# A change to a kernel

A Trainium2 kernel in raw Bass. Each change is traced through the code before it is run; then its result is given, and at the end why.

## The inputs

From the reference program:

~~~python
D_MODEL = 1024
BATCH = 1
SEQ = 256
DEPTH = 1
CHUNK = 64
N_MEM = 256
EPS = 1e-6
SB_HEADS = 8
SB_HEAD_DIM = 64
SB_WIDTH = SB_HEADS * SB_HEAD_DIM
SB_Q_BLOCK = 128
GDN_HEADS = 4
GDN_HEAD_DIM = 128
GDN_WIDTH = GDN_HEADS * GDN_HEAD_DIM
CONV_WIDTH = 4
X_HEADS = 4
X_HEAD_DIM = D_MODEL // X_HEADS
PEER_HEADS = 8
PEER_KEYS = 128
PEER_EXPERTS = PEER_KEYS * PEER_KEYS
PEER_TOPK = 16
PEER_QDIM = 256
PEER_TOKEN_BLOCK = 128
IN_SPLIT_SIZES = (SB_WIDTH, SB_WIDTH, SB_WIDTH, GDN_WIDTH, GDN_WIDTH, GDN_WIDTH, GDN_WIDTH,
                  GDN_HEADS, GDN_HEADS, D_MODEL, D_MODEL)
IN_COLS = 3 * SB_WIDTH + 4 * GDN_WIDTH + 2 * GDN_HEADS + 2 * D_MODEL
DEPTH_2 = 2
D_FF = 2816
NSA_HEADS = 8
NSA_KV_GROUPS = 2
HEAD_DIM = 64
NSA_WIDTH = NSA_HEADS * HEAD_DIM
KV_WIDTH = NSA_KV_GROUPS * HEAD_DIM
CMP_BLOCK = 32
CMP_STRIDE = 16
CMP_HIDDEN = 128
SLC_BLOCK = 64
RATIO = SLC_BLOCK // CMP_STRIDE
SLC_TOP_N = 16
WINDOW = 512
Q_BLOCK = 128
FORCE_BONUS = 1e4
CONV_K = 3
def setup_inputs(seed=0):
    out = dict(first_inputs(seed))
    for name, value in second_inputs(seed + 1).items():
        if name != "x":
            out[name + "_2"] = value
    return out
def setup_inputs(seed=0):
    import zlib
    import numpy as np
    out = dict(_drawn_inputs(seed))
    spreads = {}
    factors = {'g_cross': 3.41,
     'l0_cmp_pe_k_2': 8.0,
     'l1_ffn1_post_g_2': 2.889,
     'l1_w_dec1_2': 8.0,
     'l1_w_dec2_2': 8.0,
     'l1_k_k_2': 2.915,
     'l1_lnx_b_2': 5.228,
     'l1_ffn2_pre_g_2': 3.286,
     'l1_ffn2_post_g_2': 4.484}
    for name, (base, spread) in spreads.items():
        noise = np.random.default_rng([zlib.crc32(name.encode()), seed]).standard_normal(out[name].shape)
        drawn = base * np.exp(spread * noise) if base else spread * noise
        out[name] = __import__('jax').numpy.asarray(drawn.astype(out[name].dtype))
    for name, factor in factors.items():
        out[name] = (out[name] * factor).astype(out[name].dtype)
    return out
~~~

## The kernel

This version passes the check below. Parts that the changes do not touch are left out, as marked.

~~~python
from contextlib import ExitStack
import numpy as np
import concourse.bass as bass
from concourse import mybir
F32 = mybir.dt.float32
F32R = mybir.dt.float32r
U32 = mybir.dt.uint32
ACT = mybir.ActivationFunctionType
ALU = mybir.AluOpType
AX = mybir.AxisListType
P = 128
D = 1024
T = 256
KT = D // P
TB = T // P
# ... lines 16 to 45 left out
CONST_TILES = ["ones", "identity", "head_ones", "upto", "neg_suffix", "neg_ones", "strict", "level0"] + [f"inner{i}" for i in (1, 3, 5)]
# ... lines 47 to 72 left out
def const_tiles():
    s, t = np.arange(P)[:, None], np.arange(P)[None, :]
    tiles = {
        "ones": np.ones((P, P)), "identity": s == t, "head_ones": s // 64 == t // 64,
        "upto": s <= t, "neg_suffix": -1.0 * (s >= t), "neg_ones": -np.ones((P, P)),
# ... lines 78 to 86 left out
    for tb in range(TB):
# ... lines 88 to 99 left out
class Signals:
    def __init__(self, bank):
        self.bank, self.names = bank, {}
    def __getitem__(self, name):
        if name not in self.names:
            self.names[name] = self.bank[len(self.names)]
# ... lines 106 to 113 left out
        self.engine, self.semaphore, self.count = engine, semaphore, 0
    def did(self, instruction):
        instruction.then_inc(self.semaphore, 1)
        self.count += 1
    def settle(self):
        self.engine.wait_ge(self.semaphore, self.count)
class Weights:
    def __init__(self, nc, ctx, dram):
        sb = lambda name, slots, dtype: ctx.enter_context(nc.sbuf_tensor(name, [P, slots, CHUNK], dtype))
# ... lines 123 to 183 left out
class Kernel:
    def __init__(self, nc, ctx, dram):
        self.nc, self.ctx, self.dram = nc, ctx, dram
        self.banks = [[ctx.enter_context(nc.semaphore(f"stage{b}_{i}")) for i in range(56)]
# ... lines 188 to 194 left out
        self.ps = ctx.enter_context(nc.psum_tensor("ps", [P, 8, 512], F32))
        self.consts = self.sbuf(ctx, "consts", len(CONST_ROWS), P)
        self.columns = self.sbuf(ctx, "columns", N_COLUMNS)
        self.x = self.sbuf(ctx, "x_residual", KT, T)
        self.xn = self.sbuf(ctx, "x_normed", KT, T)
        self.late_scale = self.sbuf(ctx, "late_scale", T)
        self.token_scale = self.sbuf(ctx, "token_scale", TB)
    def sbuf(self, ctx, name, *shape, dtype=F32):
        self.tensors += 1
        return ctx.enter_context(self.nc.sbuf_tensor(f"{name}_{self.tensors}", [P, *shape], dtype))
    def pair(self, ctx, name, *shape):
        return Pair(self.sbuf(ctx, f"{name}_high", *shape, dtype=F32R), self.sbuf(ctx, f"{name}_low", *shape, dtype=F32R))
    def const(self, name):
        return self.consts[:, CONST_ROWS.index(name), :]
    def column(self, name, tile):
        at, _ = COLUMN_AT[name]
        return self.columns[:, at + tile:at + tile + 1]
    def eps(self, times=1):
        return self.const("misc")[:, EPS_AT[times]:EPS_AT[times] + 1]
# ... lines 214 to 217 left out
    def stage(self):
        signals = Signals(self.banks[self.stage_number % 2])
# ... lines 220 to 224 left out
        sp.sem_clear(s)
def over(ap, n):
    return ap.unsqueeze(1).broadcast_to([ap.shape[0], n, ap.shape[1]])
# ... lines 228 to 235 stand in the diff
                sp.dma_start(k.consts[:, 0:2, :], k.dram["consts"][:, 0:2, :]).then_inc(S["ones_loaded"], 16)
                sp.dma_start(k.consts[:, MISC, :], k.dram["consts"][:, MISC, :]).then_inc(S["misc_loaded"], 16)
                sp.dma_start(k.columns[:, :], k.dram["columns"]).then_inc(S["columns_loaded"], 16)
# ... lines 239 to 243 left out
            def _(act):
# ... lines 245 to 248 left out
                    act.activation(squares[:, 2 * q:2 * q + 2, :], k.x[:, 2 * q:2 * q + 2, :], ACT.Square)\
                       .then_inc(S["squares_ready"], 1)
                act.wait_ge(S["ones_loaded"], 16)
# ... lines 252 to 258 stand in the diff
            def _(pe):
# ... lines 260 to 268 stand in the diff
                for q in range(1, 4):
                    v.wait_ge(S["squares_ready"], q + 1)
                    own.settle()
                    own.did(v.tensor_tensor(squares[:, 0:2, :], squares[:, 0:2, :], squares[:, 2 * q:2 * q + 2, :], ALU.add))
# ... lines 273 to 284 stand in the diff
    def first(self, q):
        late = self.k.xn[:, 2 * q:2 * q + 2, :]
        self.own.did(self.v.tensor_tensor(late, late, over(self.k.late_scale[:, :], 2), ALU.mult))
    def second(self, q):
        pair = slice(2 * q, 2 * q + 2)
        self.own.settle()
        return self.v.tensor_tensor(self.k.x[:, pair, :], self.k.x[:, pair, :], self.k.xn[:, pair, :], ALU.add)
class FinalGain:
    def __init__(self, k, v, gain):
        self.k, self.v, self.gain = k, v, gain
    def tile(self, t):
        return self.v.tensor_scalar(self.k.xn[:, t, :], self.k.x[:, t, :], self.k.column(self.gain, t), None, ALU.mult)
# ... lines 297 to 301 left out
    tiles, count = k.w.arrived(pe, width), CHUNK // width
# ... lines 303 to 306 left out
        for tb in range(TB):
# ... lines 308 to 310 left out
def feature_tiles(k, pe, bank, moving, tiles):
    for t in range(KT):
        last = product(pe, k.ps[:, bank, 0:T], tiles[:, t, :], moving[:, t, :], start=t == 0, stop=t == KT - 1)
    last.then_inc(k.w.used, 1)
def project_residual(k, parts, gain, after, tokens=None, make=None):
    S, stale = k.stage()
    first = k.w.taken + (make.chunks if make else 0)
    base = 4 if make else 0
    with ExitStack() as ctx:
        squares, root = k.sbuf(ctx, "squares", KT, T), k.sbuf(ctx, "root", TB)
        table_load = k.sbuf(ctx, "table_load", 1)
        with k.nc.Block() as block:
# ... lines 323 to 329 left out
            def _(act):
                if make:
                    make.scalar(act, S)
                act.activation(table_load[:, :], k.const("ones")[:, 0:1], ACT.Sqrt)
                for i in range(KT):
# ... lines 335 to 338 left out
                    act.activation(after.high[:, i, :], k.x[:, i, :], ACT.Copy, scale=k.column(gain, i))\
                       .then_inc(S["high_ready"], 1)
                    if tokens is not None:
                        act.activation(tokens[:, i, :], k.x[:, i, :], ACT.Copy, scale=k.column(gain, i))
                act.wait_ge(S["sums_ready"], 1)
                act.activation(root[:, :], k.ps[:, 4 - base, 0:TB], ACT.Sqrt, bias=k.eps(), scale=1.0 / D)\
                   .then_inc(S["root_ready"], 1)
            @block.tensor
            def _(pe):
# ... lines 348 to 362 left out
                keep_warm(k, pe, 3, base + 1)
                pe.wait_ge(S["most_added"], 1)
                pe.wait_ge(S["squares_ready"], KT)
                for tb in range(TB):
                    for t in (0, KT - 1):
                        last = pe.matmul(k.ps[:, 4 - base, tb:tb + 1], squares[:, t, P * tb:P * tb + P], k.const("ones")[:, 0:1],
                                         start=t == 0, stop=t > 0)
                last.then_inc(S["sums_ready"], 1)
                keep_warm(k, pe, 1, base + 1)
            @block.vector
            def _(v):
# ... lines 374 to 376 left out
                def behind(i):
# ... lines 378 to 386 left out
                    v.scalar_tensor_tensor(after.low[:, i, :], k.x[:, i, :], k.column(gain, i),
# ... lines 388 to 397 left out
                v.reciprocal(k.token_scale[:, :], root[:, :])
class NsaHeads:
# ... lines 400 to 406 left out
    def __init__(self, k, ctx, m):
        sb = lambda name, *shape: k.sbuf(ctx, name, *shape)
        self.k, self.m = k, m
        self.first = k.w.taken
        self.squares, self.scale = sb("squares", KT, T), sb("inverse_rms", 2, T)
        self.by_token, self.table_load = sb("inverse_rms_tokens", TB), sb("table_load", 1)
# ... lines 413 to 423 left out
        h, tb = self.items[i]
# ... lines 425 to 440 left out
    def tensor(self, pe, S):
# ... lines 442 to 496 left out
        def transposes(i):
# ... lines 498 to 501 left out
            for b in range(2):
                for c in range(tb + 1):
                    last = pe.transpose(k.ps[:, 4 + i % 2, P * (2 * b + c):P * (2 * b + c) + P],
                                        self.p[:, i % self.RING, T * b + P * c:T * b + P * c + P], k.const("identity"))
# ... lines 506 to 545 left out
        keep_warm(k, pe, 12, 5)
        for i in range(self.N):
# ... lines 548 to 550 left out
            if i == self.BEHIND:
                keep_warm(k, pe, 4, 1)
                pe.wait_ge(S["cmp_probs_ready"], 1)
                for n in range(TB * NSA_GROUPS):
                    last = pe.transpose(k.ps[:, 2, P * n:P * n + P],
                                        self.c[:, NSA_REP * n:NSA_REP * n + NSA_REP, :].rearrange("p j n -> p (j n)"),
                                        k.const("identity"))
# ... lines 558 to 562 left out
    def scalar(self, act, S):
# ... lines 564 to 578 left out
        act.wait_ge(front["sum_ready"], 1)
# ... lines 580 to 629 left out
    def vector(self, v, S, own):
# ... lines 631 to 655 left out
        def inverses(i):
            v.wait_ge(S["totals"], i + 1)
            v.reciprocal(total[:, i, :], total[:, i, :]).then_inc(S["inverses"], 1)
# ... lines 659 to 686 left out
        def compressed_gated():
# ... lines 688 to 692 left out
            own.did(v.reciprocal(c_total[:, :], c_total[:, :]))
# ... lines 694 to 716 left out
        for t in range(KT):
            last = v.tensor_scalar(m["w_g"][:, t, :], m["w_g"][:, t, :], k.column(self.gain, t), None, ALU.mult)
# ... lines 719 to 722 left out
        own.did(v.reciprocal(self.scale[:, 1, :], self.scale[:, 0, :]))
        own.settle()
        by_column = self.scale[:, 1, :]
        for tb in range(TB):
            v.tensor_tensor_reduce(out=self.scale[:, 0, P * tb:P * tb + P], in0=self.scale[:, 1, P * tb:P * tb + P],
                                   in1=k.const("identity"), scale=1.0, scalar=0.0, op0=ALU.mult, op1=ALU.add,
# ... lines 729 to 790 left out
class RwkvNorm:
# ... lines 792 to 794 left out
    def __init__(self, k, ctx, m, parts):
        self.k, self.m, self.parts = k, m, parts
        sb = lambda name, *shape: k.sbuf(ctx, name, *shape)
        self.squares, self.spread = sb("head_squares", KT, T), sb("spread", RW_HEADS, RW_DIM)
# ... lines 799 to 803 left out
    def bank(self, q):
        return self.k.ps[:, q, :].rearrange("p (k n) -> p k n", k=2)
    def tensor(self, pe, S):
        k, y = self.k, self.k.xn
# ... lines 808 to 825 left out
    def scalar(self, act, S):
        k, m, y, norm = self.k, self.m, self.k.xn, self.norm
        for q in range(4):
            pair = slice(2 * q, 2 * q + 2)
            act.wait_ge(S["centred"], q + 1)
            act.activation(self.squares[:, pair, :], self.bank(q), ACT.Square).then_inc(S["head_squares"], 1)
        act.wait_ge(S["square_sums"], 1)
        act.activation(norm[0:RW_HEADS, 0, :], k.ps[0:RW_HEADS, 4, 0:T], ACT.Sqrt, bias=k.eps(640)[0:RW_HEADS, :],
                       scale=1.0 / RW_DIM).then_inc(S["head_roots"], 1)
        for t in range(KT):
            act.activation(m["bonus"][:, t, :], m["bonus"][:, t, :], ACT.Identity, bias=k.column("l1_lnx_b_2", t))\
# ... lines 837 to 841 left out
    def vector(self, v, S, own):
        k, m, y, norm = self.k, self.m, self.k.xn, self.norm
        v.scalar_tensor_tensor(self.centre[:, :], k.const("head_ones"), -1.0 / RW_DIM, k.const("identity"),
# ... lines 845 to 848 left out
        v.reciprocal(norm[0:RW_HEADS, 1, :], norm[0:RW_HEADS, 0, :]).then_inc(S["inverses"], 1)
        def scaled(q):
            v.wait_ge(S["spread_out"], q + 1)
            for t in (2 * q, 2 * q + 1):
                own.did(v.tensor_scalar(y[:, t, :], self.bank(q)[:, t % 2, :], k.column("l1_lnx_g_2", t), None, ALU.mult))
            own.settle()
            pair = slice(2 * q, 2 * q + 2)
            v.tensor_tensor(y[:, pair, :], y[:, pair, :], self.bank(4 + q), ALU.mult).then_inc(S["scaled"], 1)
# ... lines 857 to 877 left out
        low(2)
        gated(3)
        low(3)
def project_late(k, gain, parts, make, banks=(0, 1, 2, 3), sum_bank=4):
# ... lines 882 to 889 stand in the diff
                clear(sp, stale)
                make.load(sp, S)
                k.w.load_ahead(sp, first, KT - 1)
            @block.scalar
            def _(act):
                if make.roots_first:
                    act.activation(table_load[:, :], k.const("ones")[:, 0:1], ACT.Sqrt)
                make.scalar(act, S)
                if not make.roots_first:
                    act.activation(table_load[:, :], k.const("ones")[:, 0:1], ACT.Sqrt)
                k.w.round_high(act, first)
                for i in range(KT):
                    act.wait_ge(k.w.used, first + i + 1)
                    act.activation(squares[:, i, :], k.ps[:, banks[i % 4], 0:T], ACT.Square).then_inc(S["squares_ready"], 1)
# ... lines 904 to 910 stand in the diff
                make.tensor(pe, S)
                first_three = [k.w.arrived(pe) for _ in range(3)]
                for n, t in enumerate(make.order):
                    pe.wait_ge(S["parts_ready"], make.ready(n))
                    for i, tiles in enumerate(first_three):
                        last = product(pe, k.ps[:, banks[i], 0:T], tiles[:, t, :], parts[:, t, :],
                                       start=n == 0, stop=n == KT - 1)
                        if n == KT - 1:
                            last.then_inc(k.w.used, 1)
                for i in range(3, KT):
                    if i >= 4:
# ... lines 922 to 932 stand in the diff
                make.vector(v, S, own)
                k.w.split_low(v, first)
                for i in range(KT):
                    v.wait_ge(S["squares_ready"], i + 1)
                    v.tensor_scalar(k.xn[:, i, :], k.ps[:, banks[i % 4], 0:T], k.column(gain, i), None, ALU.mult)\
# ... lines 938 to 942 left out
                            own.did(ins)
                        else:
                            ins.then_inc(S["most_added"], 1)
# ... lines 946 to 952 stand in the diff
    CONV, QK, COPIED, Z, ALL = 12, 20, 24, 28, 44
    BA_BEFORE, BA_CHUNKS = 4, 4
    BA_LAST = BA_BEFORE + BA_CHUNKS - 1
# ... lines 956 to 963 left out
    with k.nc.Block() as block:
# ... lines 965 to 972 left out
        def _(pe):
            first_three = [k.w.arrived(pe) for _ in range(3)]
            for t in range(KT):
                pe.wait_ge(S["parts_ready"], t + 1)
                for bank, tiles in enumerate(first_three):
                    last = product(pe, k.ps[:, bank, 0:T], tiles[:, t, :], m["parts"][:, t, :], start=t == 0,
# ... lines 979 to 981 left out
            for i in range(3, ALL):
                if i == MEM_SUM:
                    pe.wait_ge(S["mem_added"], 3)
                    pe.matmul(k.ps[:, 7, 0:T], k.const("ones"), sq[:, 0, :], start=True, stop=True)\
                      .then_inc(S["mem_sum"], 1)
                if BA_BEFORE <= i <= BA_LAST:
                    pe.wait_ge(S["small_loaded"], 32)
                    tb, half = (i - BA_BEFORE) // 2, (i - BA_BEFORE) % 2
                    for t in range(4 * half, 4 * half + 4):
                        last = pe.matmul(k.ps[:, 6, 8 * tb:8 * tb + 8], k.xn[:, t, P * tb:P * tb + P],
# ... lines 992 to 1003 left out
                if i == SUMS_AFTER:
# ... lines 1005 to 1008 left out
                    for t in range(KT):
                        pe.matmul(norm_bank(t), k.const("ones"), sq[:, t, :], start=True, stop=True)\
                          .then_inc(S["sums"], 1)
        @block.vector
        def _(v):
# ... lines 1014 to 1025 left out
            def convolve(i):
                own.settle()
                for j in range(CONV_TAPS):
# ... lines 1029 to 1031 left out
                    x, g = m["conv_in"][:, tile, j:j + T], k.column("gdn_conv", CONV_TAPS * tile + j)
# ... lines 1033 to 1041 left out
            def normalise(i):
# ... lines 1043 to 1050 left out
                if 0 <= t < KT:
                    v.wait_ge(S["roots"], 1)
                    own.did(v.reciprocal(sq[:, t, :], sq[:, t, :]))
# ... lines 1054 to 1056 left out
            def mem_norm(i):
                if i == MEM_SCALE:
                    v.wait_ge(S["mem_root"], 1)
                    own.did(v.reciprocal(mem_scale[:, 1, :], mem_scale[:, 0, :]))
                t = i - MEM_TILES
                if 0 <= t < KT:
                    if t == 0:
                        own.settle()
                    v.scalar_tensor_tensor(mem[:, t, :], mem[:, t, :], k.column("g_mem", t), mem_scale[:, 1, :],
# ... lines 1066 to 1072 left out
            def normed(t):
                v.scalar_tensor_tensor(k.xn[:, t, :], k.x[:, t, :], k.column("g_mix", t), k.late_scale[:, :],
                                       ALU.mult, ALU.mult).then_inc(S["normed"], 1)
            normed(0)
            for t in range(KT):
# ... lines 1078 to 1080 left out
                v.tensor_tensor(m["parts"].low[:, t, :], k.xn[:, t, :], m["parts"].high[:, t, :].bitcast(F32),
# ... lines 1082 to 1103 left out
        def _(act):
            a = m["decay"]
            for t in range(KT):
                act.wait_ge(S["normed"], t + 1)
                act.activation(m["parts"].high[:, t, :], k.xn[:, t, :], ACT.Copy).then_inc(S["high_ready"], 1)
            k.w.round_high(act, first)
            for i in range(COPIED):
# ... lines 1111 to 1120 left out
                if i == MEM_SUM:
                    act.wait_ge(S["mem_sum"], 1)
                    act.activation(mem_scale[:, 0, :], k.ps[:, 7, 0:T], ACT.Sqrt, bias=k.eps(), scale=1.0 / D)\
# ... lines 1124 to 1129 left out
                if i == BA_LAST + 1:
# ... lines 1131 to 1135 left out
                    act.activation(a[:, 2], a[:, 2], ACT.Ln, bias=1.0).then_inc(S["softplus_log"], 1)
# ... lines 1137 to 1150 left out
            for i in range(Z, ALL):
# ... lines 1152 to 1155 left out
                if i == SUMS_AFTER + 1:
                    act.wait_ge(S["eps_added"], KT)
                    act.activation(sq[:, :, :], sq[:, :, :], ACT.Sqrt).then_inc(S["roots"], 1)
# ... lines 1159 to 1166 left out
def stick_breaking(k, m):
    S, stale = k.stage()
    H, SEG, SKEW = SB_HEADS, 3 * P, 3
    first = k.w.taken
    with ExitStack() as ctx:
        z = k.sbuf(ctx, "z_scaled", H, SEG)
        w = k.sbuf(ctx, "softplus", H, SEG)
        a = m["conv_in"][:, :, :].rearrange("p c n -> p (c n)")[:, 0:H * SEG].rearrange("p (h n) -> p h n", h=H)
        mask = k.sbuf(ctx, "segment_mask", SEG)
        table_load = k.sbuf(ctx, "table_load", 1)
        def half(h):
            return slice(64 * (h % 2), 64 * (h % 2) + 64)
        with k.nc.Block() as block:
# ... lines 1180 to 1184 left out
            def _(pe):
# ... lines 1186 to 1202 left out
                keep_warm(k, pe, 8, 6)
# ... lines 1204 to 1219 left out
            def _(act):
# ... lines 1221 to 1223 left out
                act.activation(table_load[:, :], k.const("ones")[:, 0:1], ACT.Exp)
# ... lines 1225 to 1228 left out
                for h in range(H):
                    act.wait_ge(S["exps"], h + 1)
                    act.activation(w[:, h, :], w[:, h, :], ACT.Ln, bias=1.0).then_inc(S["log_ready"], 1)
# ... lines 1232 to 1335 left out
    for bank in (1, 4):
        own.did(v.memset(k.ps[:, bank:bank + 2, 0:64 * size], 0.0))
    own.settle()
def level0(k, v, own, S, lt, u, g):
# ... lines 1340 to 1343 left out
    v.tensor_tensor(u[:, g, :, :], u[:, g, :, :], over(k.const("identity"), size), ALU.add).then_inc(S["level0"], 1)
def invert_vector(k, v, S, x, u, pc, groups, negative=False):
# ... lines 1346 to 1374 left out
def gdn_chunks(k, m):
    S, stale = k.stage()
    H = GDN_HEADS
    q, kk, vv = (lambda h: m["qkv"][:, h, :]), (lambda h: m["qkv"][:, 4 + h, :]), (lambda h: m["qkv"][:, 8 + h, :])
    with ExitStack() as ctx:
        sb = lambda name, *shape: k.sbuf(ctx, name, *shape)
# ... lines 1381 to 1385 left out
        tail, bias = sb("exp_to_end_columns", 2, H), sb("not_upto", P)
# ... lines 1387 to 1508 left out
                        v.tensor_scalar(wide_g[:, tb, h, :], k.const("ones"), m["decay"][:, 1, tb, h:h + 1],
                                        None, ALU.mult)
                        last = v.tensor_scalar(wide_b[:, tb, h, :], k.const("ones"),
                                               m["beta"][:, tb, h:h + 1], None, ALU.mult)
# ... lines 1513 to 1561 left out
class MergedBranches:
# ... lines 1563 to 1565 left out
        sb, H = (lambda name, *shape: k.sbuf(ctx, name, *shape)), GDN_HEADS
        self.part, self.squares = sb("gated", 2, 2, T), sb("head_squares", H, T)
        self.norm, self.spread, self.select = sb("norms", 2, T), sb("spread", H, P), sb("select", 2 * H - 1)
        self.table_load = sb("table_load", 1)
# ... lines 1570 to 1577 left out
        for i, tiles in enumerate(first_three):
# ... lines 1579 to 1608 left out
    def vector(self, v, S, own):
        k, m, o, H, merged, first = self.k, self.m, self.m["o_gdn"], GDN_HEADS, self.merged, self.first
        bank = lambda i: k.ps[:, i % 4, :].rearrange("p (b n) -> p b n", b=2)
        gates = m["gates"][:, :, :].rearrange("p (b i) n -> p b i n", b=2)
        own.did(v.memset(self.select[:, :], 0.0))
        own.did(v.tensor_copy(self.spread[0:H, :, :], k.const("identity")[0:H, 0:H].unsqueeze(2).broadcast_to([H, H, P])))
# ... lines 1615 to 1617 left out
        v.reciprocal(self.norm[0:H, 1, :], self.norm[0:H, 0, :]).then_inc(S["inverses"], 1)
# ... lines 1619 to 1647 left out
        for i in range(KT):
# ... lines 1649 to 1651 left out
            v.tensor_tensor(self.part[:, i % 2, :, :], gates[:, :, i, :], bank(i), ALU.mult).then_inc(S["tile_gated"], 1)
# ... lines 1653 to 1659 left out
    def scalar(self, act, S):
# ... lines 1661 to 1673 left out
        for i in range(KT):
            k.w.round_high(act, first + min(i + 2, KT))
            act.wait_ge(S["tile_merged"], i + 1)
            act.activation(self.merged.high[:, i, :], k.xn[:, i, :], ACT.Copy).then_inc(S["merged_high"], 1)
def token_mixer(k, mem, mem_parts, parts):
    with ExitStack() as ctx:
        sb = lambda name, *shape: k.sbuf(ctx, name, *shape)
# ... lines 1681 to 1699 left out
class CrossHeads:
# ... lines 1701 to 1706 left out
        self.table_load = k.sbuf(ctx, "table_load", 1)
# ... lines 1708 to 1801 left out
    def vector(self, v, S, own):
# ... lines 1803 to 1809 left out
        def probs(i):
            v.wait_ge(S["exps_ready"], i + 1)
            v.reciprocal(total[:, i:i + 1], total[:, i:i + 1]).then_inc(S["inverses"], 1)
# ... lines 1813 to 1869 left out
        sb = lambda name, *shape, dtype=F32: k.sbuf(ctx, name, *shape, dtype=dtype)
# ... lines 1871 to 1882 left out
def peer_experts(k, ctx, parts):
    S, stale = k.stage()
# ... lines 1885 to 1889 left out
    sb = lambda name, *shape, dtype=F32: k.sbuf(ctx, name, *shape, dtype=dtype)
# ... lines 1891 to 1901 left out
    with k.nc.Block() as block:
# ... lines 1903 to 1912 left out
        def _(pe):
# ... lines 1914 to 1921 left out
            for n in range(N):
# ... lines 1923 to 1929 left out
                if n == 2:
                    for i in range(4):
                        for t in range(4):
                            last = pe.transpose(k.ps[:, 4 + i, P * t:P * t + P],
                                                k.xn[:, 4 * (i % 2) + t, P * (i // 2):P * (i // 2) + P],
                                                k.const("identity"))
                        last.then_inc(S["transposed"], 1)
            key_scores(N - 1)
            def total_to_features(tb):
                for half in range(2):
                    pe.wait_ge(S["totals_out"], 2 * tb + half + 1)
                    for t in range(4):
                        at = P * (4 * half + t)
                        last = pe.transpose(k.ps[:, 4 + 2 * tb + half, P * t:P * t + P], totals[:, tb, at:at + P],
                                            k.const("identity"))
                    last.then_inc(S["features_ready"], 1)
            pe.wait_ge(S["scores_out"], N)
            for i in range(SLOTS_ALL):
# ... lines 1948 to 1951 left out
                pe.wait_ge(S["diagonals"], i + 1)
# ... lines 1953 to 1961 left out
            for tb in range(TB):
                for half in range(2):
                    pe.wait_ge(S["x_squares"], 2 * tb + half + 1)
                    for t in range(4 * half, 4 * half + 4):
                        pe.matmul(k.ps[:, X_SUM, P * tb:P * tb + P], k.const("ones"), x_squares[:, t, tb, :],
                                  start=t == 0, stop=t == KT - 1)
        @block.scalar
        def _(act):
# ... lines 1970 to 2005 left out
            for g, group in enumerate(groups):
# ... lines 2007 to 2022 left out
                for n in group:
# ... lines 2024 to 2026 left out
                    act.activation(diagonal[:, n % DIAGONALS, :], k.const("identity"), ACT.Copy, scale=weights[:, n:n + 1])\
                       .then_inc(S["diagonals"], 1)
# ... lines 2029 to 2053 left out
        def _(v):
# ... lines 2055 to 2093 left out
            def gates_of(j):
                v.wait_ge(S["gate_exps"], j + 1)
                own.did(v.reciprocal(route.total[:, j, :], route.total[:, j, :]))
# ... lines 2097 to 2136 left out
def late_parts_tensor(k, pe, S, parts, squares, sum_bank, warm=6):
    keep_warm(k, pe, warm, 3)
    first_three = [k.w.arrived(pe) for _ in range(3)]
    def sums(q):
        pe.wait_ge(S["squares_ready"], q + 1)
        for t in (2 * q, 2 * q + 1):
            last = pe.matmul(k.ps[:, sum_bank, 0:T], k.const("ones"), squares[:, t, :], start=t == 0, stop=t == KT - 1)
        return last
    for t in range(KT):
        if t in (2, 4, 6):
            sums(t // 2 - 1)
        if t == 6:
            sums(3).then_inc(S["sum_ready"], 1)
        pe.wait_ge(S["parts_ready"], t + 1)
        for bank, tiles in enumerate(first_three):
            last = product(pe, k.ps[:, bank, 0:T], tiles[:, t, :], parts[:, t, :], start=t == 0, stop=t == KT - 1)
            if t == KT - 1:
                last.then_inc(k.w.used, 1)
def late_parts_scalar(k, act, S, src, gain, parts, squares):
    for q in range(4):
        act.wait_ge(S["x_ready"], q + 1)
        for t in (2 * q, 2 * q + 1):
            act.activation(parts.high[:, t, :], src[:, t, :], ACT.Copy, scale=k.column(gain, t)).then_inc(S["high_ready"], 1)
        act.activation(squares[:, 2 * q:2 * q + 2, :], src[:, 2 * q:2 * q + 2, :], ACT.Square).then_inc(S["squares_ready"], 1)
def late_parts_vector(k, v, S, src, gain, parts, update):
    update.first(0)
    update.second(0).then_inc(S["x_ready"], 1)
    for q in range(4):
        if q < 3:
            update.first(q + 1)
        for t in (2 * q, 2 * q + 1):
            v.wait_ge(S["high_ready"], t + 1)
            v.scalar_tensor_tensor(parts.low[:, t, :], src[:, t, :], k.column(gain, t), parts.high[:, t, :].bitcast(F32),
# ... lines 2170 to 2172 left out
def ffn(k, name, final=None):
    S, stale = k.stage()
    first = k.w.taken
    pre, post = f"{name}_pre_g_2", f"{name}_post_g_2"
    def up_done(f):
        return first + 2 * (f + 1) + max(f - 1, 0)
    with ExitStack() as ctx:
        sb = lambda name, *shape: k.sbuf(ctx, name, *shape)
# ... lines 2181 to 2187 stand in the diff
        acc = k.ps[:, 4:8, :].rearrange("p b (two n) -> p (b two) n", two=2)
        with k.nc.Block() as block:
            @block.sync
            def _(sp):
                clear(sp, stale)
# ... lines 2193 to 2203 stand in the diff
                    moving = h_parts[:, f % 2, :]
                    for o in range(KT):
                        for n, (w, m) in enumerate(((tiles.high, moving.high), (tiles.high, moving.low),
                                                    (tiles.low, moving.high))):
                            last = pe.matmul(acc[:, o, :], w[:, o, :], m, start=f == n == 0 and o % 2 == 0,
                                             stop=f == FT - 1 and n == 2, skip_group_check=True)
# ... lines 2210 to 2213 left out
                for f in range(1, FT):
                    if f >= 2:
                        pe.wait_ge(S["hidden_ready"], f - 1)
                    for b in range(2):
                        if f > 1 or b:
                            feature_tiles(k, pe, 2 * (f % 2) + b, x_parts, k.w.arrived(pe))
# ... lines 2220 to 2229 stand in the diff
                if final:
                    act.activation(own_scale[:, 0, :], k.ps[:, X_SUM, 0:T], ACT.Sqrt, bias=k.eps(), scale=1.0 / D)\
                       .then_inc(S["own_root"], 1)
                k.w.round_high(act, first)
                if final:
                    act.wait_ge(S["mean_ready"], 1)
                    act.activation(scale[:, 0, :], scale[:, 1, :], ACT.Sqrt).then_inc(S["root_ready"], 1)
                else:
                    act.wait_ge(S["sum_ready"], 1)
                    act.activation(scale[:, 0, :], k.ps[:, 4, 0:T], ACT.Sqrt, bias=k.eps(), scale=1.0 / D)\
                       .then_inc(S["root_ready"], 1)
                act.activation(table_load[:, :], k.const("ones")[:, 0:1], ACT.Silu)
                k.w.round_high(act, first + 1)
                for f in range(FT):
                    act.wait_ge(S["gate_scaled"], f + 1)
                    act.activation(gate[:, f % 2, :], gate[:, f % 2, :], ACT.Silu).then_inc(S["gate_ready"], 1)
                    if f == FT - 1:
                        act.activation(table_load[:, :], k.const("ones")[:, 0:1], ACT.Sqrt)
                    k.w.round_high(act, up_done(f + 1) if f + 1 < FT else first + 3 * FT - 1)
                for b in range(4):
                    if b < 3:
                        act.wait_ge(S["pairs_done"], b + 1)
                    else:
                        act.wait_ge(k.w.used, first + 3 * FT)
                    act.activation(squares[:, 2 * b:2 * b + 2, :], acc[:, 2 * b:2 * b + 2, :], ACT.Square)\
# ... lines 2255 to 2266 stand in the diff
                own = Steps(v, S["vector_steps"])
                late_parts_vector(k, v, S, src, pre, x_parts, FinalGain(k, v, final) if final else LateBranch(k, v, own))
                if final:
                    v.wait_ge(S["own_root"], 1)
                    own.did(v.tensor_scalar(scale[:, 0, :], k.ps[:, X_SUM, 0:T], EPS / D, EPS * EPS, ALU.mult, ALU.add))
                k.w.split_low(v, first)
                if final:
                    own.settle()
                    v.wait_ge(S["sum_ready"], 1)
                    v.scalar_tensor_tensor(scale[:, 1, :], k.ps[:, 4, 0:T], 1.0 / D, scale[:, 0, :], ALU.mult, ALU.add)\
                     .then_inc(S["mean_ready"], 1)
                v.wait_ge(S["root_ready"], 1)
                own.did(v.reciprocal(scale[:, 1, :], scale[:, 0, :]))
                own.settle()
                for f in range(FT):
# ... lines 2282 to 2304 left out
                    if final and f == 1:
                        v.wait_ge(S["own_root"], 1)
                        v.reciprocal(own_scale[:, 1, :], own_scale[:, 0, :]).then_inc(S["own_scale"], 1)
# ... lines 2308 to 2310 left out
                own.settle()
                v.wait_ge(S["squares_ready"], 7)
                own.did(v.tensor_tensor(squares[:, 0:2, :], squares[:, 0:2, :], squares[:, 4:6, :], ALU.add))
                own.settle()
# ... lines 2315 to 2324 stand in the diff
                    pool.wait_ge(S["own_scale"], 1)
                    for q in range(4):
                        pair = slice(2 * q, 2 * q + 2)
                        pool.tensor_tensor(k.x[:, pair, :], k.xn[:, pair, :], over(own_scale[:, 1, :], 2), ALU.mult)\
                            .then_inc(S["x_scaled"], 1)
def nsa_mixer(k):
    with ExitStack() as ctx:
        sb = lambda name, *shape: k.sbuf(ctx, name, *shape)
# ... lines 2333 to 2337 left out
        project_late(k, "l0_mix_post_g_2", m["parts"], NsaHeads(k, ctx, m), banks=(6, 7, 2, 3))
def short_conv(k, v, own, m, z, copied, step):
# ... lines 2340 to 2344 left out
    elif step <= CONV2_TAPS:
        tap = step - 1
        own.settle()
        for i in range(4):
            w, x, y = k.column("l0_conv_w_2", CONV2_TAPS * i + tap), z[:, i, tap:tap + T], o[:, 4 + i, :]
            if tap == 0:
                own.did(v.tensor_scalar(y, x, w, k.column("l0_conv_b_2", i), ALU.mult, ALU.add))
# ... lines 2352 to 2357 left out
def rwkv_mixer(k):
    with ExitStack() as ctx:
        sb = lambda name, *shape: k.sbuf(ctx, name, *shape)
        m = {"v_tok": sb("v_tok", TB, D), "g": sb("rwkv_g", KT, T), "bonus": sb("bonus", KT, T),
             "ar": sb("a_and_r", KT, TB, 2, P), "bk": sb("b_and_k", 2, KT, T), "carry": sb("carry", KT)}
        m |= {"a": m["bk"][:, 0, :, :], "k": m["bk"][:, 1, :, :], "r": m["ar"][:, :, :, 1, :]}
        with ExitStack() as early:
            eb = lambda name, *shape: k.sbuf(early, name, *shape)
# ... lines 2366 to 2371 left out
        with ExitStack() as late:
            parts = k.pair(late, "moving", KT, T)
            project_late(k, "l1_mix_post_g_2", parts, RwkvNorm(k, late, m, parts), banks=(0, 1, 4, 5), sum_bank=2)
def make_spread(k, v, spread):
    return v.tensor_copy(spread[0:RW_HEADS, :, :], k.const("identity")[0:RW_HEADS, 0:RW_HEADS].unsqueeze(2)
                         .broadcast_to([RW_HEADS, RW_HEADS, RW_DIM]))
def rwkv_project(k, m):
    S, stale = k.stage()
# ... lines 2380 to 2390 left out
    with ExitStack() as ctx:
        sb = lambda name, *shape: k.sbuf(ctx, name, *shape)
        h = sb("h_shifted", KT, T + 1)
        down = [sb("w_dec1", KT, LORA), sb("w_g1", KT, GATE_LORA), sb("w_a1", KT, LORA)]
        w_dec_a, w_g = sb("w_dec2_a2", D), sb("w_g2", D)
# ... lines 2396 to 2402 left out
        root, scale = hidden[:, 0, :], hidden[:, 1, :]
        norm, inverse_norm = hidden[0:H2, 0, :], hidden[0:H2, 1, :]
        squares = down[0][:, :, :].rearrange("p k n -> p (k n)").rearrange("p (i n) -> p i n", i=2)
        rk = w_dec_a[:, :].rearrange("p (i n) -> p i n", i=4)
        spread = w_g[:, :].rearrange("p (h n) -> p h n", n=RW_DIM)
        delta = run = inverse = k.xn
        spare = k.late_scale[:, 0:5 * KT].rearrange("p (c k) -> p c k", k=KT)
# ... lines 2410 to 2413 left out
        two = lambda bank: k.ps[:, bank, :].rearrange("p (k n) -> p k n", k=2)
        moving = lambda c: mix[c // KT % 2]
        with k.nc.Block() as block:
# ... lines 2417 to 2424 left out
            def _(pe):
# ... lines 2426 to 2471 left out
                def values_by_tokens(q):
                    pe.wait_ge(S["bonus_made"], q + 1)
                    for tb in range(TB):
                        for t in (2 * q, 2 * q + 1):
                            at = T * tb + P * (t % 2)
                            last = pe.transpose(k.ps[:, 4 + q, at:at + P], m["v"][:, t, P * tb:P * tb + P],
                                                k.const("identity"))
                    last.then_inc(S["values_turned"], 1)
                for t in range(KT):
                    pe.wait_ge(S["squares_ready"], t // 2 + 1)
                    last = pe.matmul(k.ps[:, 7, 0:T], k.const("ones"), branch_squares[:, t, :], start=t == 0, stop=t == KT - 1)
                last.then_inc(S["sum_ready"], 1)
                keep_warm(k, pe, 12, 6)
# ... lines 2485 to 2517 left out
                for i, src in enumerate((m["a"], m["k"])):
                    if i:
                        pe.wait_ge(S["k_done"], 1)
                    for half in range(2):
                        for t in range(4):
                            last = pe.transpose(k.ps[:, 2 * i + half, P * t:P * t + P], src[:, 4 * half + t, 0:P],
                                                k.const("identity"))
# ... lines 2525 to 2527 left out
            def _(act):
# ... lines 2529 to 2534 left out
                act.wait_ge(S["sum_ready"], 1)
                act.activation(root, k.ps[:, 7, 0:T], ACT.Sqrt, bias=k.eps(), scale=1.0 / D).then_inc(S["root_ready"], 1)
# ... lines 2537 to 2544 left out
                def head_root(half):
                    act.wait_ge(S["norms"], half + 1)
                    act.activation(norm, norm, ACT.Sqrt).then_inc(S["roots"], 1)
                def lora_out(n):
                    for t in range(KT):
                        act.wait_ge(S["lora_ready"], KT * n + t + 1)
                        src = k.ps[:, 4 + (KT * n + t) % 3, 0:T]
                        if n == 0:
                            ins = act.activation(m["sig"][:, t, :], src, ACT.Sigmoid, bias=k.column("l1_w0_2", t))
                        elif n == 2:
                            ins = act.activation(m["a"][:, t, :], src, ACT.Sigmoid, bias=k.column("l1_a0_2", t))
# ... lines 2556 to 2561 left out
                for c in range(END):
# ... lines 2563 to 2585 left out
                    if c in (11, 12):
# ... lines 2587 to 2590 left out
                        for t in range(4 * (c - 11), 4 * (c - 11) + 4):
                            act.activation(gate[:, t, :], m["a"][:, t, :], ACT.Identity, scale=k.column("l1_k_a_2", t),
                                           bias=ungated[:, t:t + 1]).then_inc(S["gate_ready"], 1)
# ... lines 2594 to 2613 left out
            def _(v):
# ... lines 2615 to 2647 left out
                            own.did(v.tensor_tensor_scan(run[:, t, b], k.const("ones"), m["sig"][:, t, b], 0.0,
                                                         ALU.mult, ALU.add))
# ... lines 2650 to 2680 left out
                def inverses(half):
                    v.wait_ge(S["roots"], half + 1)
                    if half:
                        v.wait_ge(S["spread_out"], 2)
                    v.reciprocal(inverse_norm, norm).then_inc(S["inverses"], 1)
# ... lines 2686 to 2731 left out
                v.wait_ge(S["sum_ready"], 1)
# ... lines 2733 to 2811 left out
        sb = lambda name, *shape: k.sbuf(ctx, name, *shape)
# ... lines 2813 to 2819 left out
        for tb in range(TB):
            rwkv_chunk(k, m, tb)
def rwkv_chunk(k, m, tb):
    S, stale = k.stage()
# ... lines 2824 to 2833 left out
    with k.nc.Block() as block:
# ... lines 2835 to 2838 left out
        def _(pe):
# ... lines 2840 to 2848 left out
            for j in range(KT):
                pair = k.ps[:, 6 + j // 4, P * (j % 4):P * (j % 4) + P]
                if tb:
                    pe.matmul(pair, m["ar"][:, j, tb, 0, :], m["state"][:, j, :], start=True, stop=False,
                              skip_group_check=True)
# ... lines 2854 to 2860 left out
            for j in range(KT):
                pair = k.ps[:, 6 + j // 4, P * (j % 4):P * (j % 4) + P]
                if tb:
                    pe.matmul(pair, m["state"][:, j, :], m["ar"][:, j, tb, 1, :], start=True, stop=False,
                              skip_group_check=True)
# ... lines 2866 to 2913 left out
        def _(pool):
            for g in range(GROUPS):
                pool.tensor_copy(u[:, g, :, :], over(k.const("identity"), 4)).then_inc(S["identities"], 1)
# ... lines 2917 to 2948 left out
    S, stale = k.stage()
# ... lines 2950 to 3001 left out
    for name, tiles in COLUMNS:
# ... lines 3003 to 3066 left out
~~~

## The check

Each version is built for the chip and then run in the instruction-level simulator with its race detector on. The run must end, and the outputs must be finite and agree with the reference within bounds. A version can fail by a data race, a semaphore race, a deadlock, NaN or inf, wrong values, a read of memory that it has not written, or a refusal by the build. The simulator fills memory that was never written with NaN and refuses most reads of bytes that still belong to an earlier tile.

## Change 1, to the kernel above

~~~diff
--- before.py
+++ after.py
@@ -228,8 +228,8 @@
 def load_and_norm(k, mem):
     S, stale = k.stage()
     with ExitStack() as ctx:
-        squares, root = k.sbuf(ctx, "squares", KT, T), k.sbuf(ctx, "root", T)
-        table_load = k.sbuf(ctx, "table_load", 1)
+        squares, table_load = k.sbuf(ctx, "squares", KT, T), k.sbuf(ctx, "table_load", 1)
+        roots, diagonals = k.sbuf(ctx, "token_roots", 2, TB), k.sbuf(ctx, "root_diagonals", TB, P)
         with k.nc.Block() as block:
             @block.sync
             def _(sp):
@@ -252,7 +252,7 @@
                 act.wait_ge(S["misc_loaded"], 16)
                 act.activation(table_load[:, :], k.const("ones")[:, 0:1], ACT.Sqrt)
                 act.wait_ge(S["sum_ready"], 1)
-                act.activation(root[:, :], k.ps[:, 7, 0:T], ACT.Sqrt, bias=k.eps(), scale=1.0 / D)\
+                act.activation(roots[:, 0, :], k.ps[:, 7, 0:TB], ACT.Sqrt, bias=k.eps(), scale=1.0 / D)\
                    .then_inc(S["root_ready"], 1)
                 k.w.round_high(act, -1)
             @block.tensor
@@ -260,9 +260,10 @@
                 pe.wait_ge(S["ones_loaded"], 16)
                 keep_warm(k, pe, 5, 0)
                 pe.wait_ge(S["added"], 1)
-                pe.matmul(k.ps[:, 7, 0:T], k.const("ones"), squares[:, 0, :], start=True, stop=True)\
-                  .then_inc(S["sum_ready"], 1)
-                keep_warm(k, pe, 6, 0)
+                token_sums(k, pe, 7, squares[:, 0, :], True, True).then_inc(S["sum_ready"], 1)
+                keep_warm(k, pe, 1, 0)
+                spread_tokens(k, pe, S, 6, diagonals)
+                keep_warm(k, pe, 3, 0)
             @block.vector
             def _(v):
                 own = Steps(v, S["vector_steps"])
@@ -273,12 +274,30 @@
                 own.settle()
                 v.tensor_tensor(squares[:, 0, :], squares[:, 0, :], squares[:, 1, :], ALU.add).then_inc(S["added"], 1)
                 v.wait_ge(S["root_ready"], 1)
-                v.reciprocal(k.late_scale[:, :], root[:, :])
+                inverse_diagonals(k, v, own, S, roots, diagonals)
+                v.wait_ge(S["scale_spread"], 1)
+                v.tensor_copy(k.late_scale[:, :], k.ps[:, 6, 0:T])
                 k.w.split_low(v, -1)
 def keep_warm(k, pe, n, bank):
     for _ in range(n):
         pe.matmul(k.ps[:, bank, 0:T], k.const("identity"), k.consts[:, 0:2, :].rearrange("p a n -> p (a n)"),
                   start=True, stop=True)
+def token_sums(k, pe, bank, tile, start, stop):
+    for tb in range(TB):
+        last = pe.matmul(k.ps[:, bank, tb:tb + 1], tile[:, P * tb:P * tb + P], k.const("ones")[:, 0:1],
+                         start=start and tb == 0, stop=stop, skip_group_check=True)
+    return last
+def inverse_diagonals(k, v, own, S, roots, diagonals):
+    own.did(v.reciprocal(roots[:, 1, :], roots[:, 0, :]))
+    own.settle()
+    for tb in range(TB):
+        v.tensor_scalar(diagonals[:, tb, :], k.const("identity"), roots[:, 1, tb:tb + 1], None, ALU.mult)\
+         .then_inc(S["diagonals_ready"], 1)
+def spread_tokens(k, pe, S, bank, diagonals):
+    for tb in range(TB):
+        pe.wait_ge(S["diagonals_ready"], tb + 1)
+        last = pe.matmul(k.ps[:, bank, P * tb:P * tb + P], k.const("ones"), diagonals[:, tb, :], start=True, stop=True)
+    last.then_inc(S["scale_spread"], 1)
 class LateBranch:
     def __init__(self, k, v, own):
         self.k, self.v, self.own = k, v, own
@@ -882,8 +901,8 @@
     S, stale = k.stage()
     first = k.w.taken + make.chunks
     with ExitStack() as ctx:
-        squares, root = k.sbuf(ctx, "squares", KT, T), k.sbuf(ctx, "root", T)
-        table_load = k.sbuf(ctx, "table_load", 1)
+        squares, table_load = k.sbuf(ctx, "squares", KT, T), k.sbuf(ctx, "table_load", 1)
+        roots, diagonals = k.sbuf(ctx, "token_roots", 2, TB), k.sbuf(ctx, "root_diagonals", TB, P)
         with k.nc.Block() as block:
             @block.sync
             def _(sp):
@@ -904,7 +923,7 @@
                     if i < KT - 1:
                         k.w.round_high(act, first + i + 1)
                 act.wait_ge(S["sum_ready"], 1)
-                act.activation(root[:, :], k.ps[:, sum_bank, 0:T], ACT.Sqrt, bias=k.eps(), scale=1.0 / D)\
+                act.activation(roots[:, 0, :], k.ps[:, sum_bank, 0:TB], ACT.Sqrt, bias=k.eps(), scale=1.0 / D)\
                    .then_inc(S["root_ready"], 1)
             @block.tensor
             def _(pe):
@@ -922,11 +941,12 @@
                         pe.wait_ge(S["tile_out"], i - 3)
                     feature_tiles(k, pe, banks[i % 4], parts, k.w.arrived(pe))
                 pe.wait_ge(S["most_added"], 1)
-                pe.matmul(k.ps[:, sum_bank, 0:T], k.const("ones"), squares[:, 0, :], start=True, stop=False)
+                token_sums(k, pe, sum_bank, squares[:, 0, :], True, False)
                 pe.wait_ge(S["squares_ready"], KT)
-                pe.matmul(k.ps[:, sum_bank, 0:T], k.const("ones"), squares[:, KT - 1, :], start=False, stop=True)\
-                  .then_inc(S["sum_ready"], 1)
-                keep_warm(k, pe, 5, banks[0])
+                token_sums(k, pe, sum_bank, squares[:, KT - 1, :], False, True).then_inc(S["sum_ready"], 1)
+                keep_warm(k, pe, 1, banks[0])
+                spread_tokens(k, pe, S, sum_bank, diagonals)
+                keep_warm(k, pe, 2, banks[0])
             @block.vector
             def _(v):
                 own = Steps(v, S["vector_steps"])
@@ -946,7 +966,9 @@
                     if i < KT - 1:
                         k.w.split_low(v, first + i + 1)
                 v.wait_ge(S["root_ready"], 1)
-                v.reciprocal(k.late_scale[:, :], root[:, :])
+                inverse_diagonals(k, v, own, S, roots, diagonals)
+                v.wait_ge(S["scale_spread"], 1)
+                v.tensor_copy(k.late_scale[:, :], k.ps[:, sum_bank, 0:T])
 def project_in(k, m, mem, mem_parts):
     S, stale = k.stage()
     first = k.w.taken
@@ -2181,7 +2203,7 @@
         x_parts, h_parts = k.pair(ctx, "moving", KT, T), k.pair(ctx, "hidden", 2, T)
         gate, up, hidden = sb("gate", 2, T), sb("up", 2, T), sb("hidden_full", 2, T)
         squares, scale = sb("squares", KT, T), sb("inverse_rms", 2, T)
-        table_load = sb("table_load", 1)
+        roots, diagonals, table_load = sb("token_roots", 2, TB), sb("root_diagonals", TB, P), sb("table_load", 1)
         if final:
             own_scale = sb("own_inverse_rms", 2, T)
         src = k.xn if final else k.x
@@ -2193,11 +2215,6 @@
                 k.w.load_ahead(sp, first, 3 * FT - 1)
             @block.tensor
             def _(pe):
-                def ones_sum(bank, tiles, start, stop):
-                    for i in range(tiles.shape[1]):
-                        last = pe.matmul(k.ps[:, bank, 0:T], k.const("ones"), tiles[:, i, :], start=start and i == 0,
-                                         stop=stop and i == tiles.shape[1] - 1)
-                    return last
                 def down(f):
                     tiles = k.w.arrived(pe)
                     pe.wait_ge(S["hidden_ready"], f + 1)
@@ -2220,10 +2237,13 @@
                     down(f - 1)
                 down(FT - 1)
                 pe.wait_ge(S["squares_ready"], 8)
-                ones_sum(0, squares[:, 6:8, :], True, False)
+                token_sums(k, pe, 0, squares[:, 6, :], True, False)
+                token_sums(k, pe, 0, squares[:, 7, :], False, False)
                 pe.wait_ge(S["most_added"], 1)
-                ones_sum(0, squares[:, 0:1, :], False, True).then_inc(S["sum_ready"], 1)
-                keep_warm(k, pe, 5, 1)
+                token_sums(k, pe, 0, squares[:, 0, :], False, True).then_inc(S["sum_ready"], 1)
+                keep_warm(k, pe, 1, 1)
+                spread_tokens(k, pe, S, 0, diagonals)
+                keep_warm(k, pe, 2, 1)
             @block.scalar
             def _(act):
                 late_parts_scalar(k, act, S, src, pre, x_parts, squares)
@@ -2255,12 +2275,12 @@
                        .then_inc(S["squares_ready"], 1)
                 if final:
                     act.wait_ge(S["x_scaled"], 4)
-                for t in (6, 7):
+                for t in (6, 7, 4):
                     act.activation(k.xn[:, t, :], acc[:, t, :], ACT.Copy, scale=k.column(post, t))
                 act.wait_ge(S["sum_ready"], 2)
-                act.activation(scale[:, 0, :], k.ps[:, 0, 0:T], ACT.Sqrt, bias=k.eps(4), scale=4.0 / D)\
+                act.activation(roots[:, 0, :], k.ps[:, 0, 0:TB], ACT.Sqrt, bias=k.eps(4), scale=4.0 / D)\
                    .then_inc(S["root_ready"], 1)
-                for t in (4, 5):
+                for t in (5, 2, 3):
                     act.activation(k.xn[:, t, :], acc[:, t, :], ACT.Copy, scale=k.column(post, t))
             @block.vector
             def _(v):
@@ -2315,10 +2335,12 @@
                 v.tensor_tensor(squares[:, 0, :], squares[:, 0, :], squares[:, 1, :], ALU.add).then_inc(S["most_added"], 1)
                 if final:
                     v.wait_ge(S["x_scaled"], 4)
-                for t in range(4):
+                for t in range(2):
                     v.tensor_scalar(k.xn[:, t, :], acc[:, t, :], k.column(post, t), None, ALU.mult)
                 v.wait_ge(S["root_ready"], 2)
-                v.reciprocal(k.late_scale[:, :], scale[:, 0, :])
+                inverse_diagonals(k, v, own, S, roots, diagonals)
+                v.wait_ge(S["scale_spread"], 1)
+                v.tensor_copy(k.late_scale[:, :], k.ps[:, 0, 0:T])
             @block.gpsimd
             def _(pool):
                 if final:
~~~

### Trace

1. The hunks.
- `load_and_norm` allocation: `root` [T] becomes `roots` [2, TB] and `diagonals` [TB, P].
- Its scalar: Sqrt reads `ps[:, 7, 0:TB]` into `roots[:, 0, :]`.
- Its tensor: `token_sums` into bank 7, `spread_tokens` into bank 6, `keep_warm` on bank 0.
- Its vector: `inverse_diagonals`, a wait on `scale_spread`, a copy of bank 6 into `late_scale`; three new helpers, new signals `diagonals_ready` and `scale_spread`.
- `project_late`: the same scheme, with both sums and spread in `sum_bank` (4 or 2).
- `ffn`: the same in bank 0; `ones_sum` removed; the `acc` evacuation goes from scalar (6, 7), (4, 5) and vector 0..3 to scalar (6, 7, 4), (5, 2, 3) and vector 0, 1.

2. The arithmetic, with TB = 2. `token_sums` uses `tile[:, 128*tb:128*tb+128]` as the stationary operand and a ones column as the moving one, so `out[token, tb]` is the sum over feature partitions. `diagonals[p, tb, n]` is `identity[p, n]` times the inverse root of token 128*tb + p. The spread with `ones` gives `out[m, 128*tb + n]` = inverse root of token 128*tb + n on every partition m, the layout `late_scale` had before. All operands are fp32, matmul inputs are in SBUF, and the outputs are 1 and 128 columns inside one bank.

3. Do the written-bits survive two columns in one bank? The Trainium skill, page "PSUM — Partial Sum Buffer", states that a starting matmul clears the bits of the whole bank, and that a later non-starting one overwrites where the bit is clear and adds where it is set. `start=start and tb == 0` fires once per bank. In `ffn`: tile 6, tb 0 clears and writes column 0; tb 1 overwrites column 1; tiles 7 and 0 add to both columns. `project_late` follows the same path with tiles 0 and 7. In `spread_tokens` both matmuls start, and the second clears bits only, so columns 0..127 keep their data.

4. Is `identity` loaded before VectorE reads it in `load_and_norm`? It is row 1 of `CONST_TILES`, and the DMA `k.consts[:, 0:2, :]` raises `ones_loaded` by 16; the definition of `CONST_ROWS` is left out. VectorE waits on `root_ready`, raised by a Sqrt that stands behind `act.wait_ge(S["ones_loaded"], 16)`. That chain orders the load before the read.

5. The chain in each stage. The reciprocal follows the `root_ready` wait; `own.settle()` separates it from the `tensor_scalar` that takes `roots[:, 1, tb:tb + 1]` as a pointer scalar. `diagonals_ready` goes 1, 2 from VectorE alone, and TensorE waits for 1 then 2. `scale_spread` hangs on the last matmul, and matmuls complete in program order by the same PSUM page. Does the spread overwrite `sum_bank` or bank 0 under the Sqrt that reads it? The Sqrt completes, then `root_ready`, reciprocal, `diagonals_ready`, spread: the overwrite comes after the read. No wait points backwards along this chain, so it cannot deadlock.

6. `keep_warm` after the spread writes bank 0 against a copy from bank 6, `banks[0]` = 6, 0 against `sum_bank` = 4, 2, and bank 1 against bank 0 in `ffn`. The banks differ in each call. Overwriting `late_scale` follows `root_ready` as the old reciprocal did. Signals grow by two per stage against a bank of 56; the per-stage totals are not printed. SBUF grows by 2*2*4 + 2*128*4 = 1040 bytes in `ffn` and by 1040 − 1024 = 16 bytes in the other two.

7. The `ffn` bank map. `acc = k.ps[:, 4:8, :]` with `two=2` puts tiles 0, 1 in bank 4, tiles 2, 3 in bank 5, tiles 4, 5 in bank 6 and tiles 6, 7 in bank 7. After the change VectorE reads bank 4 only and ScalarE reads banks 7, 6 and 5. ScalarE's last read of bank 4 is the Square with b = 0, which raises `squares_ready` from 4 to 5, and VectorE passes `v.wait_ge(S["squares_ready"], 7)` before its reads. All eight tiles of `k.xn` are still written: 6, 7, 4, 5, 2, 3 and 0, 1. The moved copies stand behind the wait for `k.w.used` at `first + 3 * FT`, so `acc` is complete.

8. The moved writes of `k.xn`. Who read those tiles earlier in the stage? Without `final`, `LateBranch.first` and `second` on VectorE write and read `k.xn[:, pair, :]` and raise `x_ready`. ScalarE waits for `x_ready` 1..4 in `late_parts_scalar` (the printed `second(0)` raises 1; the other increments are left out), so tiles 2, 3 and 4 are released long before. With `final`, `src = k.xn`:
- GpSimd reads all four pairs and raises `x_scaled` to 4; `act.wait_ge(S["x_scaled"], 4)` precedes the copy of tile 6 and everything after it.
- VectorE reads `src[:, t, :]` for `parts.low`. ScalarE waits on `gate_scaled`; its increment is left out, and the vector `for f` loop comes after `late_parts_vector` and an `own.settle()`.
- ScalarE itself reads `src` in the Squares that raise `squares_ready` to 4.

9. Is tile 4 now written too early? It moved ahead of `act.wait_ge(S["sum_ready"], 2)`. The earlier wait `sum_ready` 1 (or `mean_ready` with `final`, raised after VectorE waited for `sum_ready` 1) follows `sums(3)`, which waited for `squares_ready` 4. That covers ScalarE's own Square of pair 2, tiles 4 and 5, so the read is complete before the rewrite. Its read of bank 6 meets no other engine in the printed lines: TensorE is by then on bank 0 or bank 1, and VectorE on SBUF `squares` or bank 4.

10. Counts of the old signals. `sum_ready` still receives 1 from `late_parts_tensor` and 1 from the last `token_sums`, both on TensorE, matching the wait for 2. `root_ready` gets 1 from the early Sqrt and 1 from the late one, matching `v.wait_ge(S["root_ready"], 2)`. The removed `ones_sum` held no waits, and both printed callers are replaced. The late Sqrt no longer writes `scale[:, 0, :]`, and its one late reader, the reciprocal, is gone with it.

11. Weighing. No fault follows from the printed lines. The riskiest new access is the spread matmul into the bank that the Sqrt has just read, closed by `pe.wait_ge(S["diagonals_ready"], tb + 1)` at the end of the `root_ready` chain. Second is the early write of `k.xn[:, 4, :]`, closed by the `x_scaled` and first `sum_ready` waits. What remains open is space and signal count in stages whose totals cannot be formed. The version is expected to pass.

Verdict before the run: it passes the check (chance of passing: 85 in 100).

### Result

The version passed the check. It also gave the right result on a Trainium2 chip.

## Why change 1 passed

A near version failed with a data race:

~~~text
PsumBankConflict: PSUM bank conflict (core 0): DVE READ(ps) and the earlier Activation READ(ps) both use PSUM bank 5, partitions 0-31, and nothing orders them: the earlier instruction is Activation instruction #1152 and engine DVE is only synchronized with Activation instructions through #1149.
Prior Instruction I-14056 : ACT Activation out=[dt.float32@x_normed_4_set+768:[[2048, 128], [1, 256]]] in=[dt.float32@ps_set+2816:[[4096, 128], [1, 256]], 0, dt.float32@columns_2_set+100:[[305, 128], [1, 1]], 0] func=ActivationFunctionType.Copy 
[cut]
~~~

From that version to this one:

~~~diff
--- before.py
+++ after.py
@@ -2276,10 +2276,10 @@
                 if final:
                     act.wait_ge(S["x_scaled"], 4)
-                for t in (6, 7):
+                for t in (6, 7, 4):
                     act.activation(k.xn[:, t, :], acc[:, t, :], ACT.Copy, scale=k.column(post, t))
                 act.wait_ge(S["sum_ready"], 2)
                 act.activation(roots[:, 0, :], k.ps[:, 0, 0:TB], ACT.Sqrt, bias=k.eps(4), scale=4.0 / D)\
                    .then_inc(S["root_ready"], 1)
-                for t in (5, 4, 3):
+                for t in (5, 2, 3):
                     act.activation(k.xn[:, t, :], acc[:, t, :], ACT.Copy, scale=k.column(post, t))
             @block.vector
@@ -2340,5 +2340,4 @@
                 v.wait_ge(S["root_ready"], 2)
                 inverse_diagonals(k, v, own, S, roots, diagonals)
-                v.tensor_scalar(k.xn[:, 2, :], acc[:, 2, :], k.column(post, 2), None, ALU.mult)
                 v.wait_ge(S["scale_spread"], 1)
                 v.tensor_copy(k.late_scale[:, :], k.ps[:, 0, 0:T])
~~~

The weak place is the `ffn` evacuation of `acc = k.ps[:, 4:8, :]`, which holds two tiles per bank: tiles 2 and 3 share bank 5. The deciding rule is in the Trainium skill, page "PSUM — Partial Sum Buffer": two engines on one bank and quadrant at once collide, read against read and disjoint columns included. The message applies the same rule.

The near version had ScalarE copy `(5, 4, 3)` after the Sqrt that raises `root_ready`, while VectorE read `acc[:, 2, :]`. The message names the copy of tile 3: output offset 768 = 3*256, input offset 2816 = 5*512 + 256, bank 5. DVE was synchronized only through #1149, and #1152 is three instructions later, which fits the Sqrt followed by tiles 5, 4, 3. The DVE read is not named in the printed text; the one VectorE read of bank 5 that the near version prints behind `v.wait_ge(S["root_ready"], 2)` is the `acc[:, 2, :]` line, and that wait does not cover the later copies.

This version removes that line and gives ScalarE `for t in (5, 2, 3)`, so one engine reads all of bank 5. VectorE keeps `for t in range(2)`, bank 4, behind `v.wait_ge(S["squares_ready"], 7)`; ScalarE's last read there raises the count to 5.

The trace in hindsight. Step 7 decided it: its bank map leaves VectorE on bank 4 and ScalarE on banks 7, 6 and 5 of `acc`. Step 11 left this split out of its ranking, though it is where the near version broke.

Some steps rested on left-out lines: step 4 on `CONST_ROWS`, and step 8 on the `x_ready` and `gate_scaled` increments.

The pass settles the doubts over SBUF space and signal count. The chip run gave the right result with the `start and tb == 0` scheme of step 3.

To carry over. When PSUM evacuation copies are redistributed between ScalarE and VectorE, map each tile to its bank and check that a bank is read by one engine at a time, or that a wait covers the other engine's last read of it. A wait on a semaphore raised before those reads does not order them.
